# A change to a kernel

A Trainium2 kernel in raw Bass. Each change is traced through the code before it is run; then its result is given, and at the end why.

## The inputs

From the reference program:

~~~python
D_MODEL = 1024
BATCH = 1
SEQ = 512
DEPTH = 2
N_A = DEPTH // 2
N_B = DEPTH - N_A
HG_DK = 128
HG_HEADS = D_MODEL // HG_DK
HG_DV = D_MODEL // HG_HEADS
HG_WIDTH = HG_HEADS * HG_DK
HG_VWIDTH = HG_HEADS * HG_DV
HG_CHUNK = 64
ATT_HD = 64
ATT_QH = D_MODEL // ATT_HD
ATT_KVH = 4
ATT_G = ATT_QH // ATT_KVH
WINDOW = 128
FFN_HIDDEN = -(-8 * D_MODEL // (3 * 256)) * 256
PLE_DIM = 256
DEEPNORM_ALPHA = (2.0 * DEPTH) ** 0.25
DEEPNORM_BETA = (8.0 * DEPTH) ** -0.25
LN_EPS = 1e-5
RMS_EPS = 1e-6
kernel_name = 'yoco_hgrn2_swa_sink_alibi_deepnorm'
_drawn_inputs = setup_inputs
def setup_inputs(seed: int = 0) -> dict:
    key = jax.random.key(seed)
    ks = jax.random.split(key, 24)
    D = D_MODEL
    nrm = lambda k, shape, scale: jax.random.normal(k, shape, jnp.float32) * scale
    kvd = ATT_KVH * ATT_HD
    qd = ATT_QH * ATT_HD
    return {
        'x': nrm(ks[0], (BATCH, SEQ, D), 1.0),
        'p': nrm(ks[1], (DEPTH, BATCH, SEQ, PLE_DIM), 1.0),
        'a_w_in': jnp.concatenate([
            nrm(ks[2], (N_A, D, 2 * HG_WIDTH), D ** -0.5),
            nrm(ks[3], (N_A, D, HG_VWIDTH), D ** -0.5 * DEEPNORM_BETA),
            nrm(ks[4], (N_A, D, HG_VWIDTH), D ** -0.5)], axis=-1),
        'a_lower_bound': nrm(ks[5], (N_A + 1, HG_WIDTH), 0.5),
        'a_norm_gain': 1.0 + nrm(ks[6], (N_A, HG_DV), 0.05),
        'a_w_out': nrm(ks[7], (N_A, HG_VWIDTH, D), HG_VWIDTH ** -0.5 * DEEPNORM_BETA),
        'kv_w': jnp.concatenate([
            nrm(ks[8], (D, kvd), D ** -0.5),
            nrm(ks[9], (D, kvd), D ** -0.5 * DEEPNORM_BETA)], axis=-1),
        'kv_b': nrm(ks[10], (2 * kvd,), 0.02),
        'b_w_q': nrm(ks[11], (N_B, D, qd), D ** -0.5),
        'b_b_q': nrm(ks[12], (N_B, qd), 0.02),
        'b_sinks': nrm(ks[13], (N_B, ATT_QH), 1.0),
        'b_w_out': nrm(ks[14], (N_B, qd, D), qd ** -0.5 * DEEPNORM_BETA),
        'b_b_out': nrm(ks[15], (N_B, D), 0.02),
        'ffn_w_gate_up': nrm(ks[16], (DEPTH, D, 2 * FFN_HIDDEN), D ** -0.5),
        'ffn_w_down': nrm(ks[17], (DEPTH, FFN_HIDDEN, D), FFN_HIDDEN ** -0.5 * DEEPNORM_BETA),
        'ple_w_up': nrm(ks[18], (DEPTH, PLE_DIM, D), PLE_DIM ** -0.5 * DEEPNORM_BETA),
        'ple_w_gate': nrm(ks[19], (DEPTH, D, D), D ** -0.5),
        'ple_b_gate': nrm(ks[20], (DEPTH, D), 0.02),
        'ln_gain': 1.0 + nrm(ks[21], (DEPTH, 3, D), 0.05),
        'ln_bias': nrm(ks[22], (DEPTH, 3, D), 0.02),
    }
def setup_inputs(seed=0):
    import zlib
    import numpy as np
    out = dict(_drawn_inputs(seed))
    spreads = {}
    factors = {'a_lower_bound': 4.652,
     'a_norm_gain': 5.055,
     'kv_b': 8.0,
     'b_b_q': 64.0,
     'b_sinks': 7.24,
     'b_b_out': 4.05,
     'ple_b_gate': 27.74}
    for name, (base, spread) in spreads.items():
        noise = np.random.default_rng([zlib.crc32(name.encode()), seed]).standard_normal(out[name].shape)
        drawn = base * np.exp(spread * noise) if base else spread * noise
        out[name] = __import__('jax').numpy.asarray(drawn.astype(out[name].dtype))
    for name, factor in factors.items():
        out[name] = (out[name] * factor).astype(out[name].dtype)
    return out
~~~

## The kernel

This version passes the check below. Parts that the changes do not touch are left out, as marked.

~~~python
from contextlib import ExitStack
import concourse.bass as bass
from concourse import mybir
F32 = mybir.dt.float32
F32R = mybir.dt.float32r
BF16 = mybir.dt.bfloat16
U16 = mybir.dt.uint16
ALU = mybir.AluOpType
ACT = mybir.ActivationFunctionType
AX_X = mybir.AxisListType.X
P = 128
def yoco_trunk(nc, x_in, p_in, a_w_in, a_lb, a_gain, a_w_out, kv_w, kv_b, w_q, b_q, sinks, w_o, b_o,
               w_gu, w_dn, w_up, w_gate, b_gate, ln_g, ln_b, out):
    S, D = x_in.shape[1:]
    NT = D // P
    TT = S // P
    HEADS = NT
    KVD = kv_w.shape[1] // 2
    KVH, HD = 4, 64
    G = D // HD // KVH
# ... lines 21 to 23 left out
    PT = w_up.shape[1] // P
    LAYERS = w_gu.shape[0]
# ... lines 26 to 28 left out
    LEVELS = P.bit_length() - 1
    FT = F // P
    PARTS = [8, 8, FT - 16]
    KMAX = NT + PT
# ... lines 33 to 39 stand in the diff
    R_HG = 0
    R_WO = R_HG + HEADS
    at = R_WO + NT // 4
    R_GU, R_DN, R_PLE = [], [], []
    for layer in range(LAYERS):
        if layer == 1:
            R_KV = at
            R_Q = R_KV + 1
            R_AO = R_Q + 2
# ... lines 49 to 59 left out
    with ExitStack() as ctx:
        def sb(name, shape, dt=F32):
            return ctx.enter_context(nc.sbuf_tensor(name, shape, dt))
        def sem(name):
            return ctx.enter_context(nc.semaphore(name))
        bank = ctx.enter_context(nc.psum_tensor("bank", [P, 8, S], F32))
        x = sb("x", [P, NT, S])
        x_hi = sb("x_hi", [P, NT, S], F32R)
        x_lo = sb("x_lo", [P, NT, S], F32R)
        mid_hi = sb("mid_hi", [P, NT, S], F32R)
        mid_lo = sb("mid_lo", [P, NT, S], F32R)
        w_raw = sb("w_raw", [P, 4, KMAX * P])
        w_hi = sb("w_hi", [P, 4, KMAX * P], F32R)
        w_lo = sb("w_lo", [P, 4, KMAX * P], F32R)
        p_rows = sb("p_rows", [P, TT, PT * P])
        pe_hi = sb("pe_hi", [P, PT, S], F32R)
        pe_lo = sb("pe_lo", [P, PT, S], F32R)
        ident = sb("ident", [P, P])
# ... lines 78 to 89 left out
        q_t, f_t, k_raw, k_dec, q_dec, g_t = (carve(S) for _ in range(6))
        s_q, s_f, s_n, v_t, s_g = (carve(S) for _ in range(5))
        v_row = carve(S).rearrange("p (c v) -> p c v", c=TT)
        a_mat = carve(S)
        kd_row = carve(3 * P).rearrange("p (c k) -> p c k", c=3)
        state = carve(3 * P).rearrange("p (c v) -> p c v", c=3)
        tot = [f_t] + [carve(S >> l) for l in range(1, LEVELS + 1)]
        o_sq, o_row, o_rms, o_inv, o_n, o_g = (carve(S) for _ in range(6))
        eye_m = carve(S // 2).bitcast(BF16)
        lvl_m = [carve(S // 4).bitcast(BF16) for _ in range(LEVELS)]
        x_rows = arena[:, 0:TT * D].rearrange("p (t d) -> p t d", t=TT)
        vec_rows = arena[:, TT * D:TT * D + 2 * P].rearrange("p (a c) -> p a c", a=2)
        taken[0] = 0
        k_pad = carve(KVH * (WIN + S)).rearrange("p (h s) -> p h s", h=KVH)
        v_all = carve(TT * KVD).rearrange("p (b v) -> p b v", b=TT)
        dist = carve(TT * 2 * WIN)
        shared = taken[0]
        scores = [carve(TT * 2 * WIN).rearrange("p (b s) -> p b s", b=TT) for _ in range(3)]
        p_t = carve(TT * 2 * WIN).rearrange("p (b h t) -> p b h t", b=TT, h=2)
        q_s = [carve(S) for _ in range(2)]
        v_cols = p_t[:, :, :, :].rearrange("p b h t -> p (b h t)").rearrange("p (u t) -> p u t", u=2)
        taken[0] = shared
        sq = [carve(S) for _ in range(2)]
        act_t = [carve(S) for _ in range(2)]
        hid = [carve(S) for _ in range(2)]
        sum_y, sum_sq, mean, mean_sq, var, rstd = (carve(S) for _ in range(6))
        out_rows = arena[:, 0:TT * D].rearrange("p (t d) -> p t d", t=TT)
        C_G, C_B = 0, LAYERS * 3 * NT
        C_KV = 2 * LAYERS * 3 * NT
        C_BQ = C_KV + 2 * KVD // P
        C_BO = C_BQ + NT
        N_A = C_BO + NT
        C_PG = N_A
        C_LB = C_PG + LAYERS * NT
        C_NG = C_LB + 2 * NT
        N_ALL = C_NG + 1
        w_landed = [sem(f"w_landed{s}") for s in range(4)]
        up_landed = [sem(f"up_landed{s}") for s in range(4)]
# ... lines 128 to 134 stand in the diff
        lb_ready = sem("lb_ready")
        p_hi_ready, p_lo_ready = sem("p_hi_ready"), sem("p_lo_ready")
        x_f32, x_hi_ready, x_ready = sem("x_f32"), sem("x_hi_ready"), sem("x_ready")
        mid_ready = sem("mid_ready")
        sq_r, sf_r, sn_r, sg_r, vt_r = (sem(n) for n in ("sig_q", "sig_f", "sig_n", "sig_g", "v_copied"))
        q_r, f_r, k_r, g_r = (sem(n) for n in ("q_ready", "forget_ready", "k_ready", "gate_ready"))
        kd0_r, kd_r, qd_r, tot_r = (sem(n) for n in ("kdec_begun", "kdec_ready", "qdec_ready", "totals"))
        pe_vtr, vrow_r, pe_diag, pe_lvl, a_r = (sem(n) for n in
                                                ("v_turned", "v_rows", "diag_done", "level_done", "a_ready"))
        pe_kt, kt_r, pe_ds, st_r, pe_o = (sem(n) for n in
                                          ("k_turned", "k_rows", "state_terms", "states", "o_done"))
        osq_r, orow_r, pe_ms, rms_r, oinv_r, on_r, og_r, oh_r = (
            sem(n) for n in ("o_squared", "o_copied", "o_mean_sq", "o_rms_r", "o_inv_r", "o_normed", "o_gated", "o_hi"))
        silu_r = [sem(f"silu{i}") for i in range(LAYERS)]
        hhi_r = [sem(f"hidden_hi{i}") for i in range(LAYERS)]
        gate_r = sem("ple_gate")
        biased = sem("ao_biased")
        y_r, sq_done, sumy_r, sumsq_r = (sem(n) for n in ("y_ready", "y_squared", "sum_y_r", "sum_sq_r"))
        stat_mm, mean_r, msq_r, var_r, std_r, rstd_r = (
            sem(n) for n in ("stat_mm", "mean_r", "mean_sq_r", "var_r", "std_r", "rstd_r"))
        cen_r, nrm_r = sem("centred"), sem("normed")
        half_done = sem("half_done")
        q_ok = sem("query_tile")
        up_r = sem("ple_last_product")
        k_w, k_ok, v_w, v_turn, v_ok = (sem(n) for n in ("k_biased", "k_both", "v_biased", "v_turned_b", "v_ok"))
        s_done, sc_r, mx_r, nmx_r, exp_r, den_r, rden_r, p_r = (
            sem(n) for n in ("scores_done", "scores_r", "max_r", "neg_max_r", "exp_r", "den_r", "rden_r", "p_r"))
        t_done, pta_r, ptb_r, pv_done, ohi_r = (sem(n) for n in ("p_turned", "pt_a", "pt_b", "pv_done", "att_hi"))
        fin_t, fin_c, stored = sem("out_turned"), sem("out_copied"), sem("stored")
# ... lines 164 to 168 left out
        def half(hf):
            return slice(hf * HALF, (hf + 1) * HALF)
        def f32(ap):
            return ap.bitcast(F32)
        def second(ap, l):
            return ap.rearrange("p (b two r) -> p b two r", two=2, r=1 << l)[:, :, 1, :]
        def first(ap, l):
            return ap.rearrange("p (b two r) -> p b two r", two=2, r=1 << l)[:, :, 0, :]
        def totals(l, which):
            t = tot[l].rearrange("p (b two) -> p b two", two=2)[:, :, which:which + 1]
# ... lines 179 to 199 stand in the diff
                    sp.wait_ge(w_lo_ready, 4 * r + s - 3)
                sp.dma_start(w_raw[:, s, 0:kt * P].rearrange("p (k n) -> p k n", k=kt), src
                             ).then_inc(w_landed[s], 16)
            def tile_of(w, n, k0, kt):
                return w[k0 * P:(k0 + kt) * P, bass.ds(n, P)].rearrange("(k p) n -> p k n", p=P)
            def square(r, w):
                for i in range(2):
                    for s in range(4):
                        load(r + i, s // 2, s % 2, tile_of(w, (4 * i + s) * P, 0, NT), NT)
# ... lines 209 to 215 stand in the diff
                head_units(h)
            square(R_WO, a_w_out[0])
            for layer in range(LAYERS):
                if layer == 1:
                    for s in range(4):
                        load(R_KV, s // 2, s % 2, tile_of(kv_w, s * P, 0, NT), NT)
                    square(R_Q, w_q[0])
                    square(R_AO, w_o[0])
                    sp.wait_ge(p_lo_ready, PT)
                    sp.dma_start(p_rows[:, :, :], p_in[1].rearrange("b (t p) d -> p (b t) d", p=P)
                                 ).then_inc(p_landed[1], 16)
                j0 = 0
                for part, n in enumerate(PARTS):
                    with sp.Fori(0, n // 2) as i:
                        for s in range(4):
                            col = (s % 2) * F + (j0 + s // 2) * P
                            load(R_GU[layer][part] + i, s // 2, s % 2,
                                 tile_of(w_gu[layer], i * (2 * P) + col, 0, NT), NT)
                    for i in range(2):
                        for s in range(4):
                            load(R_DN[layer][part] + i, s // 2, s % 2,
                                 tile_of(w_dn[layer], (4 * i + s) * P, j0, n), n)
                    j0 += n
                for i in range(2):
                    for s in range(4):
                        n0 = (4 * i + s) * P
                        load(R_PLE[layer] + i, s // 2, s % 2, tile_of(w_gate[layer], n0, 0, NT), NT)
                        sp.dma_start(w_raw[:, s, NT * P:KMAX * P].rearrange("p (k n) -> p k n", k=PT),
                                     tile_of(w_up[layer], n0, 0, PT)).then_inc(up_landed[s], 16)
            for n, (t, side) in enumerate(RESULT):
                sp.wait_ge(fin_c, n + 1)
                sp.dma_start(out[0, t * P:(t + 1) * P, side * S:(side + 1) * S],
                             out_rows[:, t, side * S:(side + 1) * S]).then_inc(stored, 16)
            sp.wait_ge(stored, 16 * 2 * TT)
        @block.gpsimd
        def _(pool):
            pool.memset(ident[:, :], 0.0).then_inc(consts, 1)
            pool.memset(ones_d[:, :], 1.0 / D).then_inc(consts, 1)
            pool.memset(ones_v[:, :], 1.0 / P).then_inc(consts, 1)
            pool.wait_ge(consts, 3)
            pool.affine_select(out=ident[:, :], in_=ident[:, :], compare_op=ALU.not_equal, fill=1.0, base=0,
# ... lines 257 to 261 left out
            pool.affine_select(out=eye_m, in_=eye_m, compare_op=ALU.not_equal, fill=1.0, base=0,
                               pattern=[[0, TT], [-1, P]], channel_multiplier=1).then_inc(masks, 1)
# ... lines 264 to 268 left out
            for l in range(LEVELS):
                pool.affine_select(out=lvl_m[l], in_=lvl_m[l], compare_op=ALU.is_ge, fill=0.0,
                                   base=(1 << l) - 1, pattern=[[0, TT], [2 << l, 64 >> l], [0, 1 << l]],
                                   channel_multiplier=-1).then_inc(masks, 1)
            def head(h):
# ... lines 274 to 277 left out
                for l in range(LEVELS):
# ... lines 279 to 282 left out
                    pair = tot[l].rearrange("p (b two) -> p b two", two=2)
                    pool.tensor_tensor(tot[l + 1], pair[:, :, 0], pair[:, :, 1], ALU.mult).then_inc(tot_r, 1)
# ... lines 285 to 289 left out
            def centre(n):
                for hf in range(2):
                    pool.wait_ge(mean_r, 2 * n + hf + 1)
                    for k in range(NT):
                        pool.tensor_tensor(x[:, k, half(hf)], x[:, k, half(hf)], mean[:, half(hf)], ALU.subtract
                                           ).then_inc(cen_r, 1)
            for n in range(3 * LAYERS):
                centre(n)
                if n == 0:
                    pool.wait_ge(x_ready, x_before(1))
                    pool.memset(k_pad[:, :, 0:WIN], 0.0).then_inc(far_ready, 1)
                    d = dist.rearrange("p (b s) -> p b s", b=TT)
                    pool.iota(dist, pattern=[[0, TT], [-1, 2 * WIN]], base=WIN, channel_multiplier=1,
                              allow_small_or_imprecise_dtypes=True).then_inc(far_ready, 1)
                    pool.wait_ge(far_ready, 2)
                    pool.affine_select(out=dist, in_=dist, compare_op=ALU.is_ge, fill=FAR, base=WIN,
                                       pattern=[[0, TT], [-1, 2 * WIN]], channel_multiplier=1
                                       ).then_inc(far_ready, 1)
                    pool.wait_ge(far_ready, 3)
                    pool.affine_select(out=dist, in_=dist, compare_op=ALU.is_ge, fill=FAR, base=-1,
                                       pattern=[[0, TT], [1, 2 * WIN]], channel_multiplier=-1
                                       ).then_inc(far_ready, 1)
                    pool.wait_ge(far_ready, 4)
# ... lines 313 to 318 stand in the diff
                    act.wait_ge(w_landed[s], 16 * (r + 1))
                    if kt > NT:
                        layer = R_PLE.index(r if r in R_PLE else r - 1)
                        act.wait_ge(up_landed[s], 16 * (2 * layer + r - R_PLE[layer] + 1))
# ... lines 323 to 339 stand in the diff
                act.activation(s_f, bank[:, 1, :], ACT.Sigmoid).then_inc(sf_r, 1)
                act.activation(s_n, bank[:, 1, :], ACT.Sigmoid, scale=-1.0).then_inc(sn_r, 1)
            def project_vg(i):
                act.wait_ge(unit_done, 4 * i + 4)
                act.activation(v_t, bank[:, 2, :], ACT.Copy).then_inc(vt_r, 1)
                act.activation(s_g, bank[:, 3, :], ACT.Sigmoid).then_inc(sg_r, 1)
            def keys(h):
                act.wait_ge(pe_kt, h + 1)
                act.activation(kd_row[:, :, :], bank[:, 6, 0:3 * P].rearrange("p (c k) -> p c k", c=3), ACT.Copy
                               ).then_inc(kt_r, 1)
            def readout(h):
                act.wait_ge(pe_o, h + 1)
                act.activation(o_sq, bank[:, 6, :], ACT.Square).then_inc(osq_r, 1)
                act.activation(o_row, bank[:, 6, :], ACT.Copy).then_inc(orow_r, 1)
                act.wait_ge(pe_ms, h + 1)
                act.activation(o_rms, bank[:, 7, :], ACT.Sqrt, bias=eps_rms).then_inc(rms_r, 1)
            def mixed(h):
                act.wait_ge(og_r, h + 1)
                act.activation(mid_hi[:, bass.ds(h, 1), :].rearrange("p a s -> p (a s)"), o_g, ACT.Copy
# ... lines 359 to 367 stand in the diff
                    mixed(i - 2)
                split_hi(i + 1, 0, NT)
                act.wait_ge(q_r, i)
                act.wait_ge(k_r, i)
                project(i)
# ... lines 373 to 380 left out
            split_hi(R_WO, 1, NT)
# ... lines 382 to 385 left out
            def squares(n, r, par):
                pp = 2 * r + par
                if pp == NT // 2 - 1:
                    act.activation(vec[0:1, N_ALL + 1 + n:N_ALL + 2 + n], eps_rms[0:1, :], ACT.Sqrt)
# ... lines 390 to 397 left out
            def norm(n, take_half=None):
# ... lines 399 to 410 left out
                def apply(hf, ks):
                    for k in ks:
# ... lines 413 to 415 left out
                        act.activation(x[:, k, half(hf)], x[:, k, half(hf)], ACT.Identity,
                                       scale=vec[:, C_G + c:C_G + c + 1], bias=vec[:, C_B + c:C_B + c + 1]
                                       ).then_inc(x_f32, 1)
                        if n < 3 * LAYERS - 1:
                            act.wait_ge(x_f32, done)
                            act.activation(x_hi[:, k, half(hf)], x[:, k, half(hf)], ACT.Copy
                                           ).then_inc(x_hi_ready, 1)
# ... lines 423 to 437 left out
            def hidden(layer, part, i, par):
                r = R_GU[layer][part] + i
                n = sum(PARTS[:part]) + 2 * i + par
                act.wait_ge(unit_done, 4 * r + 2 * par + 2)
                act.activation(act_t[par], bank[:, 2 * par, :], ACT.Silu).then_inc(silu_r[layer], 1)
                act.wait_ge(bank_free[par], freed(r + 1))
                act.activation(mid_hi[:, bass.ds(2 * i + par, 1), :].rearrange("p a s -> p (a s)"), hid[par],
                               ACT.Copy).then_inc(hhi_r[layer], 1)
            def last_tile(to, hf, r, n, func, bias):
                if hf == 0:
                    act.wait_ge(half_done, n + 1)
                else:
                    act.wait_ge(unit_done, 4 * r + 4)
                return act.activation(to[:, half(hf)], bank[:, 3 if hf == 0 else 0, 0:HALF], func, bias=bias)
            def gate(layer, i, par):
# ... lines 453 to 455 left out
                for u in range(2):
# ... lines 457 to 459 left out
                    act.wait_ge(unit_done, 4 * r + 2 * par + (2 if j < NT - 2 else 1))
# ... lines 461 to 465 left out
            for layer in range(LAYERS):
                if layer == 1:
                    split_hi(R_KV, 1, NT)
                    act.wait_ge(unit_done, 4 * R_KV + 2)
                    act.wait_ge(far_ready, 1)
                    for u in range(2):
                        for side in range(2):
                            at_ = slice(HD * side, HD * side + HD)
                            ins = act.activation(k_pad[at_, 2 * u + side, WIN:], bank[at_, u, :], ACT.Identity,
                                                 bias=vec[at_, C_KV + u:C_KV + u + 1])
                            ins.then_inc(bank_free[0] if u and side else k_w, 1)
                    split_hi(R_Q, 0, NT)
                    act.wait_ge(unit_done, 4 * R_KV + 4)
                    for u in range(2):
                        act.activation(v_cols[:, u, :], bank[:, 2 + u, :], ACT.Identity,
                                       bias=vec[:, C_KV + 2 + u:C_KV + 3 + u]
# ... lines 482 to 489 stand in the diff
                            act.activation(mid_hi[:, t, :], bank[:, 6, :], ACT.Copy).then_inc(ohi_r, 1)
                        if 3 <= n < QH + 3:
                            act.wait_ge(t_done, n - 2)
                            if n > 3:
                                act.wait_ge(pv_done, n - 3)
                            act.activation(p_t[:, 0:2, :, :].rearrange("p b h t -> p (b h t)"), bank[:, 4, :],
                                           ACT.Copy).then_inc(pta_r, 1)
                        if n < QH:
# ... lines 498 to 500 left out
                            for blk in range(TT):
# ... lines 502 to 505 left out
                        if 1 <= n <= QH:
# ... lines 507 to 509 left out
                            for blk in range(TT):
                                ins = act.activation(at_[:, blk, :], at_[:, blk, :], ACT.Copy,
                                                     scale=stat[:, c, 4, blk:blk + 1])
                            ins.then_inc(p_r, 1)
                    def project_out(i, par):
                        r = R_AO + i
                        for u in range(2):
# ... lines 517 to 519 left out
                            act.wait_ge(unit_done, 4 * r + 2 * par + (2 if j < NT - 2 else 1))
                            if i or par:
                                act.wait_ge(y_r, (NT + 1) * 3 + j - 1)
                            act.activation(act_t[u], bank[:, 2 * par + u, :], ACT.Identity,
                                           bias=vec[:, C_BO + j:C_BO + j + 1]).then_inc(biased, 1)
                        squares(3, i, par)
                    def project_last(hf):
                        if hf == 0:
                            act.wait_ge(y_r, (NT + 1) * 3 + NT - 2)
                        last_tile(act_t[1], hf, R_AO + 1, 3, ACT.Identity, vec[:, C_BO + NT - 1:C_BO + NT]
# ... lines 530 to 532 left out
                    embedding_hi(1)
                for part, n in enumerate(PARTS):
                    r = R_GU[layer][part]
                    def gate_up(i, next_kt):
                        split_hi(r + i, 1, NT)
                        hidden(layer, part, i, 0)
                        split_hi(r + i + 1, 0, next_kt)
# ... lines 540 to 551 left out
                    c = C_PG + NT * layer + NT - 1
                    last_tile(act_t[1], hf, R_PLE[layer] + 1, 3 * layer + 2, ACT.Sigmoid, vec[:, c:c + 1]
                              ).then_inc(gate_r, 1)
                rounds(R_PLE[layer], 2, KMAX, NT if layer == 0 else None, embed)
# ... lines 556 to 580 stand in the diff
                for k in range(PT):
# ... lines 582 to 590 stand in the diff
                dve.wait_ge(sf_r, i + 1)
                dve.tensor_scalar(f_t, s_f, lbs[:, 1, bass.ds(i, 1)], lbs[:, 0, bass.ds(i, 1)], ALU.mult, ALU.add
                                  ).then_inc(f_r, 1)
                dve.wait_ge(sn_r, i + 1)
                dve.tensor_scalar(k_raw, s_n, lbs[:, 1, bass.ds(i, 1)], None, ALU.mult).then_inc(k_r, 1)
# ... lines 596 to 602 left out
            def scores_of(h, read_before):
# ... lines 604 to 607 left out
                for l in range(LEVELS):
# ... lines 609 to 617 left out
                    dve.copy_predicated(second(a_mat, l), lvl_m[l].bitcast(U16).rearrange(shape, r=1 << l),
                                        bank[:, 4 + l % 2, 0:S // 2].rearrange(shape, r=1 << l)).then_inc(a_r, 1)
# ... lines 620 to 632 left out
            def gated(h):
                dve.wait_ge(orow_r, h + 1)
                dve.wait_ge(g_r, h + 1)
                dve.scalar_tensor_tensor(o_n, o_row, vec[:, C_NG:C_NG + 1], g_t, ALU.mult, ALU.mult
                                         ).then_inc(on_r, 1)
            def readout(h, piece):
                if 1 <= piece <= 4:
                    if piece == 1:
                        dve.wait_ge(rms_r, h + 1)
                    at_ = slice((piece - 1) * P, piece * P)
# ... lines 643 to 647 left out
                elif piece == 6:
                    dve.wait_ge(oh_r, h + 1)
                    at_ = bass.ds(h, 1)
                    dve.tensor_tensor(mid_lo[:, at_, :].rearrange("p a s -> p (a s)"), o_g,
                                      f32(mid_hi[:, at_, :]).rearrange("p a s -> p (a s)"), ALU.subtract
# ... lines 653 to 661 stand in the diff
                split_lo(i + 1, 0, NT)
                project(i)
                states(i - 1)
                dve.wait_ge(pe_o, i)
# ... lines 666 to 672 left out
            split_lo(R_WO, 1, NT)
# ... lines 674 to 699 left out
            def norm(n, take_half):
# ... lines 701 to 713 left out
                def low(hf, k):
                    if n < 3 * LAYERS - 1:
                        dve.wait_ge(x_hi_ready, x_before(n) + NT * hf + k + 1)
                        dve.tensor_tensor(x_lo[:, k, half(hf)], x[:, k, half(hf)], f32(x_hi[:, k, half(hf)]),
                                          ALU.subtract).then_inc(x_ready, 1)
# ... lines 719 to 749 left out
            def add_to_stream(n, r0, scale, final):
                def take(i, par):
                    r = r0 + i
                    for u in range(2):
# ... lines 754 to 756 left out
                        dve.wait_ge(unit_done, 4 * r + 2 * par + u + 1)
# ... lines 758 to 768 left out
            def add_half(n, r, scale):
                def take(hf):
                    if hf == 0:
                        dve.wait_ge(half_done, n + 1)
                    else:
                        dve.wait_ge(unit_done, 4 * r + 4)
# ... lines 775 to 778 left out
            def hidden(layer, part, i, par):
# ... lines 780 to 786 left out
                dve.tensor_tensor(mid_lo[:, at_, :].rearrange("p a s -> p (a s)"), hid[par],
                                  f32(mid_hi[:, at_, :]).rearrange("p a s -> p (a s)"), ALU.subtract
# ... lines 789 to 791 left out
            for layer in range(LAYERS):
                if layer == 1:
                    split_lo(R_KV, 1, NT)
# ... lines 795 to 800 left out
                    split_lo(R_Q, 0, NT)
# ... lines 802 to 806 left out
                    dve.wait_ge(sink_landed, 16)
                    def query_tile(j):
                        dve.wait_ge(unit_done, 4 * R_Q + j + 1)
                        dve.tensor_scalar(q_s[j % 2], bank[:, 7, :], vec[:, C_BQ + j:C_BQ + j + 1], ASCALE,
                                          ALU.add, ALU.mult).then_inc(q_ok, 1)
                        if j % 2:
                            free_bank(j // 2 % 2)
                    query_tile(0)
# ... lines 815 to 821 stand in the diff
                                dve.wait_ge(pv_done, n - 3)
                            dve.tensor_copy(p_t[:, 2:4, :, :].rearrange("p b h t -> p (b h t)"), bank[:, 5, :]
                                            ).then_inc(ptb_r, 1)
                        if n < QH:
# ... lines 826 to 844 left out
                        if n >= 5 and n % 2:
                            t = (n - 5) // 2
                            dve.wait_ge(ohi_r, t + 1)
                            dve.tensor_tensor(mid_lo[:, t, :], bank[:, 6, :], f32(mid_hi[:, t, :]),
                                              ALU.subtract).then_inc(mid_ready, 1)
# ... lines 850 to 919 left out
        def _(pe):
# ... lines 921 to 930 left out
            def pair(r, par, kt, hi, lo, ready, base, also=None, taken=None, ks=None):
                for k in range(kt) if ks is None else ks:
                    if k == 0:
                        free(r, par, taken)
                    if ready is not None:
                        pe.wait_ge(ready, base + k + 1)
                    for u in range(2):
                        s = 2 * par + u
                        if k == 0:
                            pe.wait_ge(w_lo_ready, 4 * r + s + 1)
                        ins = product(bank[:, s, :], s, k, hi[:, k, :], lo[:, k, :], k == 0, k == kt - 1)
                        if k == kt - 1:
                            ins.then_inc(unit_done, 1)
                    if also is not None:
                        also(k)
            def opening(r, n, up=None):
                free(r, 0)
                for hf in range(2):
                    for k in range(NT):
                        pe.wait_ge(x_ready, x_before(n) + NT * hf + k + 1)
                        for s in range(2):
                            if k == 0 and hf == 0:
                                pe.wait_ge(w_lo_ready, 4 * r + s + 1)
                            ins = product(bank[:, s, half(hf)], s, k, x_hi[:, k, half(hf)], x_lo[:, k, half(hf)],
                                          k == 0, k == NT - 1)
                            if up is None and hf and k == NT - 1:
                                ins.then_inc(unit_done, 1)
            def up_product(to, s, cols):
                for k in range(PT):
                    ins = product(to, s, NT + k, pe_hi[:, k, cols], pe_lo[:, k, cols], k == 0, k == PT - 1)
                return ins
            def statistics(n, hf):
# ... lines 963 to 968 left out
                pe.matmul(to[:, HALF:S], ones_d[:, :], sum_sq[:, at_], start=True, stop=False)
                pe.wait_ge(sq_done, (NT + 1) * n + NT + hf)
                pe.matmul(to[:, HALF:S], ones_d[:, :], sq[1][:, at_], start=False, stop=True
                          ).then_inc(stat_mm, 1)
            def closing(r, kt, hi, lo, ready, base, n, up=False):
                whole = slice(0, S)
                free(r, 1)
                pe.wait_ge(w_lo_ready, 4 * r + 3)
                for k in range(kt):
                    if ready is not None:
                        pe.wait_ge(ready, base + k + 1)
                    ins = product(bank[:, 2, :], 2, k, hi[:, k, :], lo[:, k, :], k == 0, k == kt - 1)
# ... lines 981 to 983 left out
                ins.then_inc(unit_done, 1)
                pe.wait_ge(w_lo_ready, 4 * r + 4)
                for k in range(kt):
                    ins = product(bank[:, 3, 0:HALF], 3, k, hi[:, k, half(0)], lo[:, k, half(0)],
                                  k == 0, k == kt - 1)
# ... lines 989 to 992 left out
                for k in range(kt):
                    ins = product(bank[:, 0, 0:HALF], 3, k, hi[:, k, half(1)], lo[:, k, half(1)],
                                  k == 0, k == kt - 1)
                    if k == 3:
                        statistics(n, 0)
                if up:
# ... lines 999 to 1019 stand in the diff
                    for t in range(TT):
# ... lines 1021 to 1029 stand in the diff
                    for c in range(TT):
                        ins = pe.transpose(bank[:, 6, c * P:(c + 1) * P], v_t[:, c * P:(c + 1) * P], ident[:, :])
                    ins.then_inc(pe_vtr, 1)
                    pe.wait_ge(k_r, h + 1)
                    pe.wait_ge(q_r, h + 1)
                    for c in range(TT):
                        at_ = slice(c * P, (c + 1) * P)
                        ins = pe.matmul(bank[:, 7, at_], k_raw[:, at_], q_t[:, at_], start=True, stop=True)
                    ins.then_inc(pe_diag, 1)
                elif 2 <= step <= LEVELS + 1:
# ... lines 1040 to 1046 left out
                    for c in range(TT):
                        at_ = slice(c * P, (c + 1) * P)
# ... lines 1049 to 1052 left out
                elif step == LEVELS + 2:
                    pe.wait_ge(kd_r, LEVELS * h + LEVELS)
                    pe.wait_ge(vrow_r, h + 1)
                    for c in range(3):
                        ins = pe.transpose(bank[:, 6, c * P:(c + 1) * P], k_dec[:, c * P:(c + 1) * P], ident[:, :])
# ... lines 1058 to 1065 left out
                elif step == LEVELS + 6:
# ... lines 1067 to 1069 left out
                    for c in range(TT):
                        at_ = slice(c * P, (c + 1) * P)
                        ins = pe.matmul(bank[:, 6, at_], v_row[:, c, :], a_mat[:, at_], start=True, stop=c == 0)
                        if c:
                            ins = pe.matmul(bank[:, 6, at_], state[:, c - 1, :], q_dec[:, at_],
                                            start=False, stop=True)
                    ins.then_inc(pe_o, 1)
# ... lines 1077 to 1084 stand in the diff
                pair(i, 1, NT, x_hi, x_lo, None, 0, lambda k: recur(h, NT + k), g_r)
            last = HEADS - 1
            steps = [(0, range(last - 1), 0), (1, range(last - 1), last - 1), (0, [last - 1], last - 1),
                     (1, [last - 1], last)]
            for par, ks, first_step in steps:
                pair(R_WO, par, NT, mid_hi, mid_lo, mid_ready, M_HG, lambda k: recur(last, first_step + k),
                     (k_r, g_r)[par], ks)
            recur(last, 2 * last)
            pair(R_WO, 0, NT, mid_hi, mid_lo, mid_ready, M_HG, ks=[last])
            pair(R_WO, 1, NT, mid_hi, mid_lo, mid_ready, M_HG, ks=[last])
            def rounds(r0, n, kt, hi, lo, ready, base):
                if n:
                    with pe.Fori(r0, r0 + n) as r:
                        pair(r, 0, kt, hi, lo, ready, base)
                        pair(r, 1, kt, hi, lo, ready, base)
            pair(R_WO + 1, 0, NT, mid_hi, mid_lo, None, 0)
            closing(R_WO + 1, NT, mid_hi, mid_lo, None, 0, 0)
            for layer in range(LAYERS):
                if layer == 1:
                    opening(R_KV, 2)
                    pair(R_KV, 1, NT, x_hi, x_lo, None, 0)
                    def query_tile(j, ks):
                        for k in ks:
                            if k == 0:
                                pe.wait_ge(w_lo_ready, 4 * R_Q + j + 1)
                                if j:
                                    pe.wait_ge(q_ok, j)
                            ins = product(bank[:, 7, :], j % 4, k, x_hi[:, k, :], x_lo[:, k, :],
                                          k == 0, k == NT - 1)
                        if NT - 1 in ks:
                            ins.then_inc(unit_done, 1)
                    def scores_of(n):
                        b, g = n % 2, n // G
                        rows = slice(HD * (n % 2), HD * (n % 2) + HD)
# ... lines 1119 to 1123 left out
                        for blk in range(TT):
                            ins = pe.matmul(bank[:, 2 * b + blk // 2, (blk % 2) * 2 * WIN:(blk % 2 + 1) * 2 * WIN],
                                            q_s[n // 2 % 2][rows, blk * P:(blk + 1) * P],
# ... lines 1127 to 1144 left out
                    for n in range(QH + 3):
# ... lines 1146 to 1166 left out
                        if 3 <= n:
                            m = n - 3
                            kvh, t = m // G, m // 2
                            rows = slice(HD * (m % 2), HD * (m % 2) + HD)
# ... lines 1171 to 1200 left out
                for pp in range(NT // 2 - 1):
                    r, par = R_PLE[layer] + pp // 2, pp % 2
                    if pp == 0:
                        opening(r, n - 1, up=True)
                        pe.wait_ge(p_lo_ready, PT * (layer + 1))
                    else:
                        free(r, par)
                        for k in range(NT):
                            for s in (2 * par, 2 * par + 1):
                                if k == 0:
                                    pe.wait_ge(w_lo_ready, 4 * r + s + 1)
                                product(bank[:, s, :], s, k, x_hi[:, k, :], x_lo[:, k, :], k == 0, k == NT - 1)
                        pe.wait_ge(bank_free[1 - par], freed(r + par))
                    for u in range(2):
                        up_product(bank[:, 4 + u, :], 2 * par + u, slice(0, S)).then_inc(unit_done, 1)
                closing(R_PLE[layer] + 1, NT, x_hi, x_lo, None, 0, n, up=True)
            for hf in range(2):
                for k in range(NT):
                    pe.wait_ge(x_f32, x_before(3 * LAYERS - 1) + NT * hf + k + 1)
# ... lines 1220 to 1243 left out
~~~

## The check

Each version is built for the chip and then run in the instruction-level simulator with its race detector on. The run must end, and the outputs must be finite and agree with the reference within bounds. A version can fail by a data race, a semaphore race, a deadlock, NaN or inf, wrong values, a read of memory that it has not written, or a refusal by the build. The simulator fills memory that was never written with NaN and refuses most reads of bytes that still belong to an earlier tile.

## Change 1, to the kernel above

~~~diff
--- before.py
+++ after.py
@@ -33,7 +33,7 @@
     HALF = S // 2
     FAR = 1e30
     assert S == 512 and TT == 4 and NT == 8 and PARTS[2] % 2 == 0
-    SPLIT_AT = {0: 1, 2: 2, 6: 3, 10: 4, 14: 5}
+    SPLIT_AT = {0: 2, 1: 3, 2: 4, 3: 5, 5: 6, 7: 7, 9: 8, 11: 9, 13: 10, 14: 11}
     OUT_AT = {15: [(0, [0, 1, 2, 3])], 16: [(0, [4]), (1, [0, 1, 2])], 17: [(1, [3, 4]), (0, [5]), (1, [5])],
               18: [(0, [6]), (1, [6])]}
     RESULT = [(2 * hf + t, side) for hf in range(2) for side in range(2) for t in range(2)]
@@ -128,7 +128,8 @@
         w_hi_ready, w_lo_ready = sem("w_hi_ready"), sem("w_lo_ready")
         unit_done = sem("unit_done")
         bank_free = [sem("bank_free0"), sem("bank_free1")]
-        rows_landed, vecs_landed, sink_landed = sem("rows_landed"), sem("vecs_landed"), sem("sink_landed")
+        rows_landed = [sem("rows_landed0"), sem("rows_landed1")]
+        vecs_landed, sink_landed = sem("vecs_landed"), sem("sink_landed")
         p_landed = [sem("p_landed0"), sem("p_landed1")]
         consts, masks, far_ready = sem("consts"), sem("masks"), sem("far_ready")
         turned, turn_read = sem("turned"), sem("turn_read")
@@ -179,21 +180,6 @@
             return t.to_broadcast([P, S >> (l + 1), 1 << l])
         @block.sync
         def _(sp):
-            sp.dma_start(vec_rows[0:C_B, 0, :], ln_g.rearrange("l c (t p) -> (l c t) p", p=P)
-                         ).then_inc(vecs_landed, 16)
-            sp.dma_start(vec_rows[C_B:C_KV, 0, :], ln_b.rearrange("l c (t p) -> (l c t) p", p=P)
-                         ).then_inc(vecs_landed, 16)
-            sp.dma_start(vec_rows[C_KV:C_BQ, 0, :], kv_b.rearrange("(t p) -> t p", p=P)).then_inc(vecs_landed, 16)
-            sp.dma_start(vec_rows[C_BQ:C_BO, 0, :], b_q.rearrange("l (t p) -> (l t) p", p=P)
-                         ).then_inc(vecs_landed, 16)
-            sp.dma_start(vec_rows[C_BO:N_A, 0, :], b_o.rearrange("l (t p) -> (l t) p", p=P)
-                         ).then_inc(vecs_landed, 16)
-            sp.dma_start(vec_rows[0:C_LB - N_A, 1, :], b_gate.rearrange("l (t p) -> (l t) p", p=P)
-                         ).then_inc(vecs_landed, 16)
-            sp.dma_start(vec_rows[C_LB - N_A:C_NG - N_A, 1, :], a_lb.rearrange("l (t p) -> (l t) p", p=P)
-                         ).then_inc(vecs_landed, 16)
-            sp.dma_start(vec_rows[C_NG - N_A:N_ALL - N_A, 1, :], a_gain).then_inc(vecs_landed, 16)
-            sp.dma_start(x_rows, x_in.rearrange("b (t p) d -> p (b t) d", p=P)).then_inc(rows_landed, 16)
             def load(r, par, u, src, kt):
                 s = 2 * par + u
                 if not (isinstance(r, int) and r == 0):
@@ -209,7 +195,15 @@
             def head_units(h):
                 for s in range(4):
                     load(h, s // 2, s % 2, tile_of(a_w_in[0], s * D + h * P, 0, NT), NT)
-            head_units(0)
+            def rows(side):
+                at_ = slice(side * S, (side + 1) * S)
+                sp.dma_start(x_rows[:, :, at_], x_in[:, :, at_].rearrange("b (t p) d -> p (b t) d", p=P)
+                             ).then_inc(rows_landed[side], 16)
+            rows(0)
+            for s in range(4):
+                if s == 2:
+                    rows(1)
+                load(0, s // 2, s % 2, tile_of(a_w_in[0], s * D, 0, NT), NT)
             sp.dma_start(p_rows[:, :, :], p_in[0].rearrange("b (t p) d -> p (b t) d", p=P)).then_inc(p_landed[0], 16)
             sp.dma_start(sink[:, :], sinks[0:1, :].to_broadcast([P, QH])).then_inc(sink_landed, 16)
             with sp.Fori(1, HEADS) as h:
@@ -313,6 +307,9 @@
                     pool.memset(d[:, 0, 0:WIN], FAR).then_inc(far_ready, 1)
         @block.scalar
         def _(act):
+            def split_unit_hi(r, s, kt):
+                act.wait_ge(w_landed[s], 16 * (r + 1))
+                act.activation(w_hi[:, s, 0:kt * P], w_raw[:, s, 0:kt * P], ACT.Copy).then_inc(w_hi_ready, 1)
             def split_hi(r, par, kt):
                 for u in range(2):
                     s = 2 * par + u
@@ -323,17 +320,32 @@
                     if not (isinstance(r, int) and r == 0):
                         act.wait_ge(unit_done, 4 * r + 2 * par - 2)
                     act.activation(w_hi[:, s, 0:kt * P], w_raw[:, s, 0:kt * P], ACT.Copy).then_inc(w_hi_ready, 1)
-            split_hi(0, 0, NT)
+            act.dma_start(vec_rows[0:C_B, 0, :], ln_g.rearrange("l c (t p) -> (l c t) p", p=P)
+                         ).then_inc(vecs_landed, 16)
+            act.dma_start(vec_rows[C_B:C_KV, 0, :], ln_b.rearrange("l c (t p) -> (l c t) p", p=P)
+                         ).then_inc(vecs_landed, 16)
+            act.dma_start(vec_rows[C_KV:C_BQ, 0, :], kv_b.rearrange("(t p) -> t p", p=P)).then_inc(vecs_landed, 16)
+            act.dma_start(vec_rows[C_BQ:C_BO, 0, :], b_q.rearrange("l (t p) -> (l t) p", p=P)
+                         ).then_inc(vecs_landed, 16)
+            act.dma_start(vec_rows[C_BO:N_A, 0, :], b_o.rearrange("l (t p) -> (l t) p", p=P)
+                         ).then_inc(vecs_landed, 16)
+            act.dma_start(vec_rows[0:C_LB - N_A, 1, :], b_gate.rearrange("l (t p) -> (l t) p", p=P)
+                         ).then_inc(vecs_landed, 16)
+            act.dma_start(vec_rows[C_LB - N_A:C_NG - N_A, 1, :], a_lb.rearrange("l (t p) -> (l t) p", p=P)
+                         ).then_inc(vecs_landed, 16)
+            act.dma_start(vec_rows[C_NG - N_A:N_ALL - N_A, 1, :], a_gain).then_inc(vecs_landed, 16)
+            for k in range(NT):
+                act.wait_ge(turned, k + 1)
+                act.activation(x[:, k, :], bank[:, 4 + k % 4, :], ACT.Copy).then_inc(x_f32, 1)
+                act.activation(x_hi[:, k, :], bank[:, 4 + k % 4, :], ACT.Copy).then_inc(x_hi_ready, 1)
+                if k == 0:
+                    split_hi(0, 0, NT)
             act.wait_ge(lb_ready, 1)
             act.activation(lbs[:, 0, :], lbs[:, 2, :], ACT.Sigmoid).then_inc(lb_ready, 1)
-            for k in range(NT):
-                act.wait_ge(x_f32, k + 1)
-                act.activation(x_hi[:, k, :], x[:, k, :], ACT.Copy).then_inc(x_hi_ready, 1)
             def embedding_hi(layer):
                 for k in range(PT):
                     act.wait_ge(turned, 1 + NT + PT * layer + k + 1)
                     act.activation(pe_hi[:, k, :], bank[:, 4 + k, :], ACT.Copy).then_inc(p_hi_ready, 1)
-            embedding_hi(0)
             def project(i):
                 act.wait_ge(unit_done, 4 * i + 2)
                 act.activation(s_q, bank[:, 0, :], ACT.Sigmoid).then_inc(sq_r, 1)
@@ -359,9 +371,10 @@
                                ).then_inc(oh_r, 1)
             eps_rms = vec[:, N_ALL:N_ALL + 1]
             split_hi(0, 1, NT)
+            project(0)
             split_hi(1, 0, NT)
-            project(0)
             project_vg(0)
+            embedding_hi(0)
             def head(i):
                 split_hi(i, 1, NT)
                 if not (isinstance(i, int) and i == 1):
@@ -482,8 +495,9 @@
                                        ).then_inc(bank_free[1] if u else v_w, 1)
                     for n in range(QH + 4):
                         if n in SPLIT_AT:
-                            g = SPLIT_AT[n]
-                            split_hi(R_Q + g // 2, g % 2, NT)
+                            j = SPLIT_AT[n]
+                            act.wait_ge(unit_done, 4 * R_Q + j - 3)
+                            split_unit_hi(R_Q + j // 4, j % 4, NT)
                         if n >= 5 and n % 2:
                             t = (n - 5) // 2
                             act.wait_ge(pv_done, 2 * t + 2)
@@ -556,25 +570,26 @@
                 norm(3 * layer + 2, gate_last)
         @block.vector
         def _(dve):
+            def split_unit_lo(r, s, kt):
+                dve.wait_ge(w_hi_ready, 4 * r + s + 1)
+                dve.tensor_tensor(w_lo[:, s, 0:kt * P], w_raw[:, s, 0:kt * P], f32(w_hi[:, s, 0:kt * P]),
+                                  ALU.subtract).then_inc(w_lo_ready, 1)
             def split_lo(r, par, kt):
                 for u in range(2):
-                    s = 2 * par + u
-                    dve.wait_ge(w_hi_ready, 4 * r + s + 1)
-                    dve.tensor_tensor(w_lo[:, s, 0:kt * P], w_raw[:, s, 0:kt * P], f32(w_hi[:, s, 0:kt * P]),
-                                      ALU.subtract).then_inc(w_lo_ready, 1)
+                    split_unit_lo(r, 2 * par + u, kt)
             dve.memset(vec[:, N_ALL:N_ALL + 1], 1e-6)
-            dve.wait_ge(turned, 1)
+            for k in range(NT):
+                dve.wait_ge(x_f32, k + 1)
+                dve.wait_ge(x_hi_ready, k + 1)
+                dve.tensor_tensor(x_lo[:, k, :], x[:, k, :], f32(x_hi[:, k, :]), ALU.subtract).then_inc(x_ready, 1)
+                if k == 0:
+                    split_lo(0, 0, NT)
+            dve.wait_ge(turned, NT + 1)
             dve.tensor_copy(vec[:, 0:N_A], bank[:, 4, 0:N_A])
             dve.tensor_copy(vec[:, N_A:N_ALL], bank[:, 4, P:P + N_ALL - N_A]).then_inc(turn_read, 1)
             dve.wait_ge(turn_read, 1)
             dve.tensor_tensor(lbs[:, 2, :], vec[:, C_LB:C_LB + NT], vec[:, C_LB + NT:C_LB + 2 * NT], ALU.subtract
                               ).then_inc(lb_ready, 1)
-            for k in range(NT):
-                dve.wait_ge(turned, 2 + k)
-                dve.tensor_copy(x[:, k, :], bank[:, 4 + (k + 1) % 4, :]).then_inc(x_f32, 1)
-                dve.wait_ge(x_hi_ready, k + 1)
-                dve.tensor_tensor(x_lo[:, k, :], x[:, k, :], f32(x_hi[:, k, :]), ALU.subtract).then_inc(x_ready, 1)
-            split_lo(0, 0, NT)
             dve.wait_ge(lb_ready, 2)
             dve.tensor_scalar(lbs[:, 1, :], lbs[:, 0, :], -1.0, 1.0, ALU.mult, ALU.add).then_inc(lb_ready, 1)
             def embedding_lo(layer):
@@ -582,9 +597,7 @@
                     dve.wait_ge(p_hi_ready, PT * layer + k + 1)
                     dve.tensor_tensor(pe_lo[:, k, :], bank[:, 4 + k, :], f32(pe_hi[:, k, :]), ALU.subtract
                                       ).then_inc(p_lo_ready, 1)
-            embedding_lo(0)
             dve.memset(a_mat, 0.0).then_inc(a_r, 1)
-            dve.wait_ge(lb_ready, 3)
             def project(i):
                 dve.wait_ge(sq_r, i + 1)
                 dve.scalar_tensor_tensor(q_t, bank[:, 0, :], QSCALE, s_q, ALU.mult, ALU.mult).then_inc(q_r, 1)
@@ -653,9 +666,11 @@
                                       ).then_inc(mid_ready, 1)
             split_lo(0, 1, NT)
             dve.wait_ge(masks, 2 + 3 * LEVELS)
+            dve.wait_ge(lb_ready, 3)
+            project(0)
             split_lo(1, 0, NT)
-            project(0)
             query(0)
+            embedding_lo(0)
             def head(i):
                 split_lo(i, 1, NT)
                 scores_of(i - 1, not (isinstance(i, int) and i == 1))
@@ -815,7 +830,7 @@
                     for n in range(QH + 4):
                         b = n % 2
                         if n in SPLIT_AT:
-                            split_lo(R_Q + SPLIT_AT[n] // 2, SPLIT_AT[n] % 2, NT)
+                            split_unit_lo(R_Q + SPLIT_AT[n] // 4, SPLIT_AT[n] % 4, NT)
                         if 3 <= n < QH + 3:
                             dve.wait_ge(t_done, n - 2)
                             if n > 3:
@@ -999,21 +1014,25 @@
                     ins = up_product(bank[:, 1, 0:HALF], 3, half(1))
                 ins.then_inc(unit_done, 1)
                 statistics(n, 1)
+            def turn_stream(ks):
+                for k in ks:
+                    if k >= 4:
+                        pe.wait_ge(x_hi_ready, k - 3)
+                    for t in range(TT):
+                        ins = pe.transpose(bank[:, 4 + k % 4, t * P:(t + 1) * P],
+                                           x_rows[:, t, k * P:(k + 1) * P], ident[:, :])
+                    ins.then_inc(turned, 1)
             pe.wait_ge(consts, 4)
+            pe.wait_ge(rows_landed[0], 16)
+            turn_stream(range(4))
+            pair(0, 0, NT, x_hi, x_lo, x_ready, 0, ks=range(4))
+            pe.wait_ge(rows_landed[1], 16)
+            turn_stream(range(4, NT))
             pe.wait_ge(vecs_landed, 16 * 8)
+            pe.wait_ge(x_hi_ready, 5)
             pe.transpose(bank[:, 4, 0:N_A], vec_rows[0:N_A, 0, :], ident[0:N_A, 0:N_A])
             pe.transpose(bank[:, 4, P:P + N_ALL - N_A], vec_rows[0:N_ALL - N_A, 1, :],
                          ident[0:N_ALL - N_A, 0:N_ALL - N_A]).then_inc(turned, 1)
-            pe.wait_ge(rows_landed, 16)
-            for k in range(NT):
-                if k == 3:
-                    pe.wait_ge(turn_read, 1)
-                if k >= 4:
-                    pe.wait_ge(x_f32, k - 3)
-                for t in range(TT):
-                    ins = pe.transpose(bank[:, 4 + (k + 1) % 4, t * P:(t + 1) * P],
-                                       x_rows[:, t, k * P:(k + 1) * P], ident[:, :])
-                ins.then_inc(turned, 1)
             def turn_embedding(layer):
                 pe.wait_ge(p_landed[layer], 16)
                 for k in range(PT):
@@ -1021,9 +1040,6 @@
                         ins = pe.transpose(bank[:, 4 + k, t * P:(t + 1) * P], p_rows[:, t, k * P:(k + 1) * P],
                                            ident[:, :])
                     ins.then_inc(turned, 1)
-            pe.wait_ge(x_f32, NT)
-            turn_embedding(0)
-            pe.wait_ge(p_lo_ready, PT)
             def recur(h, step):
                 if step == 1:
                     pe.wait_ge(vt_r, h + 1)
@@ -1077,8 +1093,12 @@
                 elif step == LEVELS + 7:
                     pe.wait_ge(osq_r, h + 1)
                     pe.matmul(bank[:, 7, :], ones_v[:, :], o_sq, start=True, stop=True).then_inc(pe_ms, 1)
-            pair(0, 0, NT, x_hi, x_lo, x_ready, 0)
+            pair(0, 0, NT, x_hi, x_lo, x_ready, 0, ks=range(4, NT))
             pair(0, 1, NT, x_hi, x_lo, x_ready, 0)
+            pe.wait_ge(turn_read, 1)
+            pe.wait_ge(x_hi_ready, 6)
+            turn_embedding(0)
+            pe.wait_ge(p_lo_ready, PT)
             with pe.Fori(1, HEADS) as i:
                 h = i - 1
                 pair(i, 0, NT, x_hi, x_lo, None, 0, lambda k: recur(h, k), k_r)
~~~

### Trace

1. Hunks in order.
- `SPLIT_AT`: pair index replaced by unit index, ten entries, j=2..11.
- `rows_landed` becomes two semaphores.
- SP: eight vector DMAs removed; `x_rows` loaded in two column halves among the round-0 weight loads.
- ACT: `split_unit_hi` added; vector DMAs issued here; ACT now writes both `x` and `x_hi` from banks 4-7, with `split_hi(0, 0)` after k=0; `project(0)` moves before `split_hi(1, 0)`, `embedding_hi(0)` after `project_vg(0)`.
- ACT and DVE attention loops: one unit per `SPLIT_AT` entry.
- DVE: x_lo loop first, vector copies after `turned` NT+1, `embedding_lo(0)` after `query(0)`, `project(0)` before `split_lo(1, 0)`, `lb_ready` 3 wait moved.
- PE: `turn_stream`, vector transposes after the stream, first pair cut at k=4, embedding after `pair(0, 1)`.

2. Loads. `rows(0)` covers columns 0..511 of each row, which k=0..3 read (`k * P:(k + 1) * P` ends at 512). `rows(1)` covers 512..1023, for k=4..7. PE waits 16 on the matching semaphore before each. Both sides are [128, 4, 512]. The four loads of round 0 use `s * D`, equal to `s * D + h * P` with h=0. The vector DMAs leave from ACT, an HWDGE issuer by the Trainium skill's DMA page; PE waits `16 * 8`, the full total, so early partial counts cannot satisfy it.

3. Banks 4-7 in the stream. PE k=0..3 fills banks 4,5,6,7, `turned` 1..4. ACT k waits `turned` k+1 and reads bank `4 + k % 4` twice. PE k=4 rewrites bank 4 after `x_hi_ready` 1, k=5 bank 5 after 2, k=7 bank 7 after 4. Is the x copy, signalled only on `x_f32`, also finished? It precedes the x_hi copy on ACT, and the Trainium skill's PSUM page calls the ScalarE queue strict FIFO. The retained vector copies also put two bank reads behind one `turn_read` increment. DVE no longer reads these banks for x; it reads `x` after `x_f32` and `x_hi` after `x_hi_ready`. No conflict remains.

4. Vector transposes. They rewrite bank 4, last holding k=4, after `x_hi_ready` 5. They make `turned` 9, and DVE waits `NT + 1` = 9. The embedding uses banks 4 and 5: `turn_read` 1 frees bank 4, `x_hi_ready` 6 frees bank 5. Its `turned` values are 10 and 11; ACT waits `1 + NT + PT * layer + k + 1` = 10, 11. Closed.

5. Start-up deadlock? PE's first pair needs `w_lo_ready` 1 and 2. ACT after k=0 splits units 0,1 once landed; DVE after k=0 subtracts them. Meanwhile ACT k=1..3 need only `turned` 2..4, already issued before the pair. PE k=4..7 need `x_hi_ready` 1..4, then vectors need 5, which ACT gives after `turned` 5. DVE then gets `turned` 9 and gives `lb_ready` 1; ACT gives 2; DVE gives 3. ACT `split_hi(0, 1)` and DVE `split_lo(0, 1)` need only the landed weights. `pair(0, 0, ks=range(4, NT))` needs `x_ready` 5..8, made before DVE's wait on `turned` 9. It reaches `unit_done` 2, which ACT's `project(0)` awaits. `split_hi(1, 0)` waits `unit_done` 4+0-2 = 2. `project_vg(0)` waits 4, from `pair(0, 1)`, which needs `w_lo_ready` 4. No cycle so far.

6. PE then stands at `p_lo_ready` PT before the head loop. DVE reaches `embedding_lo(0)` only after `query(0)`. Could `query(0)` need a PE step inside the loop, such as `recur(0, 1)`? The body of `query` is left out. In the printed lines DVE ran `query(0)` before `head(1)`, and the inputs q_t and f_t are both produced by `project(0)`. No printed line shows a wait on a PE recurrence step; this stays unproven, not a fault. ACT's embedding follows `project_vg(0)` and needs only `turned`.

7. Arena overlay. Assuming carving starts at 0 (the opening lines are left out), `x_rows` covers columns 0..4095, `vec_rows` 4096..4351; q_t..g_t cover 0..3071, s_q 3072, s_f 3584, s_n 4096. Could `project(0)` overwrite rows still being transposed? `unit_done` 2 comes from PE after every stream and vector transpose. MATMULs complete in program order by the TensorE page, so ACT's wait covers those reads; DVE's q_t write waits `sq_r`. The `a_mat` memset follows `turned` 9. Closed.

8. Split accumulation. `pair(0, 0, ks=range(4))` starts banks 0 and 1 at k=0 and never reaches k=7; the second call has start only when `k == 0`, so it accumulates, and increments `unit_done` at 7. Intervening transposes clear bits of banks 4-7 only, since a zero region is one bank. Sums in 0 and 1 survive. `free` is called once, at k=0.

9. Constants. `f_t` uses `lbs[:, 1]`; `lb_ready` 3 is waited for before `project(0)`. `eps_rms` is memset before DVE's `lb_ready` 1, on which ACT waits before its Sqrt uses. Counts of `x_f32`, `x_hi_ready`, `x_ready` remain 8 each, so `x_before` bases hold.

10. Attention splits. Slot j%4 was last read by unit j-4, whose count is `4 * R_Q + j - 3`. j=2 waits 4R_Q-1, unit 2 of R_KV; j=4 waits 4R_Q+1, query tile 0; j=11 waits 4R_Q+8, tile 7. Exact each time. Every unit 2..11 is split once, in order, so `w_hi_ready` and `w_lo_ready` stay dense; units 0,1 come from `split_hi(R_Q, 0)`. DVE follows `w_hi_ready`, hence the same release. SP reload still waits `w_lo_ready` of that slot.

11. Does ACT wait too early on a tile? n=5 waits tile 2, needed for head 4; n=7 tile 3 for head 6; n=9 tile 4 for head 8; n=11 tile 5; n=13 tile 6 for head 12. Each head's exponent belongs to the preceding ACT iteration. n=14 waits tile 7 (+8), exactly the old value 4(R_Q+2)+2-2 at the same n. n=2 and n=3 wait +1 and +2, where the old n=2 waited +2.

12. Is a split now too late? Tiles 3, 5 and 7 move from n=0,2,6 to 1,3,7. Tile 7 goes into bank 7 only after `q_ok` 7, when tile 6 is in `q_s[0]`, overwriting tile 4, so after the scores of heads 8 and 9. The split at n=7 precedes that. Likewise tile 5 follows the scores of heads 4 and 5 and is split at n=3; tile 3 follows heads 0 and 1 and is split at n=1. Unit 9 moves from 10 to 11, but `OUT_AT` starts at 15; units 10,11 at 13,14 precede project-out pair 1 at 16. The PE schedule lines are left out, but the `q_s` reuse bounds it.

13. Forecast. No printed line yields a race, lost count or cycle. The riskiest new access is the reuse of banks 4-7 after `x_hi_ready`, closed by `pe.wait_ge(x_hi_ready, k - 3)` with ACT's FIFO order. The remaining doubt is a deadlock through the unseen `query` body. The version is expected to pass.

Verdict before the run: it passes the check (chance of passing: 86 in 100).

### Result

The version passed the check.

## Why change 1 passed

A near version failed with a semaphore race:

~~~text
SemaphoreRace: PE (I-4879) waits for semaphore $113 rows_landed >= 16, which can be met by SP (I-52) (incremented it to 16) and also by SP (I-55) (incremented it to 32): on hardware the wait may pass after either.
~~~

From that version to this one:

~~~diff
--- before.py
+++ after.py
@@ -129,5 +129,6 @@
         unit_done = sem("unit_done")
         bank_free = [sem("bank_free0"), sem("bank_free1")]
-        rows_landed, vecs_landed, sink_landed = sem("rows_landed"), sem("vecs_landed"), sem("sink_landed")
+        rows_landed = [sem("rows_landed0"), sem("rows_landed1")]
+        vecs_landed, sink_landed = sem("vecs_landed"), sem("sink_landed")
         p_landed = [sem("p_landed0"), sem("p_landed1")]
         consts, masks, far_ready = sem("consts"), sem("masks"), sem("far_ready")
@@ -198,5 +199,5 @@
                 at_ = slice(side * S, (side + 1) * S)
                 sp.dma_start(x_rows[:, :, at_], x_in[:, :, at_].rearrange("b (t p) d -> p (b t) d", p=P)
-                             ).then_inc(rows_landed, 16)
+                             ).then_inc(rows_landed[side], 16)
             rows(0)
             for s in range(4):
@@ -1023,8 +1024,8 @@
                     ins.then_inc(turned, 1)
             pe.wait_ge(consts, 4)
-            pe.wait_ge(rows_landed, 16)
+            pe.wait_ge(rows_landed[0], 16)
             turn_stream(range(4))
             pair(0, 0, NT, x_hi, x_lo, x_ready, 0, ks=range(4))
-            pe.wait_ge(rows_landed, 32)
+            pe.wait_ge(rows_landed[1], 16)
             turn_stream(range(4, NT))
             pe.wait_ge(vecs_landed, 16 * 8)
~~~

The easiest place to break is the split load of `x_rows`. SP issues `rows(0)`, two weight loads, then `rows(1)`, with no wait between the two row transfers. PE must know that columns 0..511 have landed before `turn_stream(range(4))` transposes them.

The version holds because each half counts on its own semaphore, `.then_inc(rows_landed[side], 16)`. The waits are `pe.wait_ge(rows_landed[0], 16)` and `pe.wait_ge(rows_landed[1], 16)`, so each can be met by one DMA only.

In the near version both halves add to one `rows_landed`. The message says PE (I-4879), waiting for 16, can be released by SP (I-52) or by SP (I-55). These are likely `rows(0)` and `rows(1)`. The message gives the deciding rule. The Trainium skill's DMA page gives the chip's reason: two DMAs in flight on one semaphore can fill the count between them, so 16 need not mean the first half has landed.

The shared `vecs_landed` is safe because `pe.wait_ge(vecs_landed, 16 * 8)` asks for all eight transfers' increments together. Reuse of banks 4-7 is held by `pe.wait_ge(x_hi_ready, k - 3)`, since ACT's second read of the bank makes that increment and its first read stands ahead in a queue that the PSUM page calls strict FIFO.

The trace in hindsight. Step 2 decided the near fault's place: it matched each half's wait to its own semaphore. It did not say why one shared semaphore would fail, and step 13 ranked the bank reuse as riskier. The recounts agree: `turned` reaches 8 for the stream, 9 for the vectors, 10 and 11 for the embedding, and the slot waits run from `4 * R_Q - 1` for j=2 to `4 * R_Q + 8` for j=11.

The pass settles, in the simulator, step 6's open doubt about the unseen body of `query`, and steps 7, 11 and 12, which rested partly on left-out arena, exponent and PE schedule lines. The chip is not run.

To carry over. When one DMA is split into two that are in flight together and the consumer waits for the first half alone, check that each half has its own completion semaphore; a shared one is sound where the wait asks for the full total.
